# A change to a kernel

A Trainium2 kernel in Tile for eight cores. Each change is traced through the code before it is run; then its result is given, and at the end why.

## The inputs

From the reference program:

~~~python
D_MODEL = 2048
BATCH = 1
SEQ = 256
DEPTH = 1
D_MIX = D_MODEL
HEAD_DIM = 128
ATT_HEADS = (D_MIX // 2) // HEAD_DIM
D_ATT = ATT_HEADS * HEAD_DIM
D_RNN = D_MIX - D_ATT
RNN_BLOCKS = 8
RNN_BLOCK = D_RNN // RNN_BLOCKS
CONV_WIDTH = 4
LRU_C = 8.0
Q_BLOCK = 128
COL_Q = 0
COL_K = COL_Q + D_ATT
COL_V = COL_K + D_ATT
COL_F = COL_V + D_ATT
COL_RX = COL_F + ATT_HEADS
COL_RG = COL_RX + D_RNN
D_IN_PROJ = COL_RG + D_RNN
N_GROUPS = 4
EXPERTS_PER_GROUP = 8
N_EXPERTS = N_GROUPS * EXPERTS_PER_GROUP
TOP_K_INNER = 2
D_EXPERT = D_MODEL // 8
D_PLE = 256
FORGET_BIAS_INIT = 2.0
EPS = 1e-6
kernel_name = "hymba_fox_rglru_hmoe_layer"
~~~

The reference program's inputs, by name, type and shape, before any split over the cores:

~~~text
x: bfloat16 [1, 256, 2048]
p: bfloat16 [1, 1, 256, 256]
mix_norm: bfloat16 [1, 2048]
w_in: bfloat16 [1, 2048, 5128]
b_forget: bfloat16 [1, 8]
q_norm: bfloat16 [1, 128]
k_norm: bfloat16 [1, 128]
conv_w: bfloat16 [1, 4, 1024]
conv_b: bfloat16 [1, 1024]
w_rec_gate: bfloat16 [1, 8, 128, 128]
b_rec_gate: bfloat16 [1, 1024]
w_in_gate: bfloat16 [1, 8, 128, 128]
b_in_gate: bfloat16 [1, 1024]
lru_lambda: bfloat16 [1, 1024]
w_out: bfloat16 [1, 2048, 2048]
ffn_norm: bfloat16 [1, 2048]
w_router_group: bfloat16 [1, 2048, 4]
w_router_expert: bfloat16 [1, 2048, 32]
w_expert_gate: bfloat16 [1, 32, 2048, 256]
w_expert_up: bfloat16 [1, 32, 2048, 256]
w_expert_down: bfloat16 [1, 32, 256, 2048]
ple_norm: bfloat16 [1, 2048]
w_ple_gate: bfloat16 [1, 2048, 2048]
w_ple_up: bfloat16 [1, 256, 2048]
~~~

## The kernel

This version passes the check below. Parts that the changes do not touch are left out, as marked.

~~~python
import numpy as np
import concourse.bass as bass
from concourse import mybir
from concourse.replica_groups import get_cc_xor_peer_info, get_hbm_peer
RG = [list(range(8))]
BF = mybir.dt.bfloat16
FH = mybir.dt.float16
F32 = mybir.dt.float32
U32 = mybir.dt.uint32
I32 = mybir.dt.int32
AF = mybir.ActivationFunctionType
OP = mybir.AluOpType
AX = mybir.AxisListType
C8 = ("core_a", "core_b", "hbm")
SL = ("hbm", "core_a", "core_b")
EPS = 1e-6
MIX_SCALE = 1.0 / 64.0
CAP = 64
LIMIT = CAP
RW = 37
DEPTH = 4
LNEXP = "natural_log_exp_and_others"
EXPS = "exp_and_others"
# ... lines 24 to 27 left out
        "w_in": (None, "hbm", None),
        "conv_w": (None, None, C8),
        "conv_b": (None, C8),
        "w_rec_gate": (None, C8, None, None),
        "b_rec_gate": (None, C8),
        "w_in_gate": (None, C8, None, None),
        "b_in_gate": (None, C8),
        "lru_lambda": (None, C8),
        "w_out": (None, None, SL),
        "ffn_norm": (None, SL),
        "w_router_group": (None, SL, None),
        "w_router_expert": (None, SL, None),
        "ple_norm": (None, SL),
        "w_ple_gate": (None, None, SL),
        "w_ple_up": (None, None, SL),
    }
def col_slice(r):
    return (r % 2) * 4 + r // 2
def swap_with_pair(tc, nc, cc, dst, src, sem):
    for arm in tc.SwitchCoreId([mybir.EngineType.Pool], n=128):
        peer = get_hbm_peer(arm.pa)
        cc.remote_dma(dst, src, remote_sem=sem, pid=peer.peer_pid, routing_id=peer.peer_routing_id,
                      dma_engine_mask=peer.peer_dma_mask)
    cc.wait_inc(sem, 16, acquire=[dst])
def kernel(tc, ins, outs):
    nc = tc.nc
    ins = {k: v[tuple(slice(None) for _ in v.shape)] for k, v in ins.items()}
    out = outs[0]
    V, S, G, T = nc.vector, nc.scalar, nc.gpsimd, nc.tensor
    sync_dep = mybir.DependencyInfo(mybir.DependencyClass.Sync, mybir.DependencyReason.DATA)
    pid = nc.sync.partition_id()
    pidV = nc.vector.partition_id()
    pidG = nc.gpsimd.partition_id()
    with tc.sbuf_pool(name="w", bufs=1) as wp, tc.sbuf_pool(name="s", bufs=1) as sp, \
            tc.psum_pool(name="ps", bufs=1) as pp, \
            tc.manual_schedule():
        def ps(tag, shape, dt=F32, name=None):
            return pp.tile(shape, dt, tag=tag, name=name or ("ps_" + tag))
        def st(shape, dt=F32, name=None, tag=None):
            return sp.tile(shape, dt, name=name, tag=tag or name)
        mrall = wp.tile([128, 8, 256], FH, name="mrall")
        maall = wp.tile([128, 8, 256], FH, name="maall")
        rtall = wp.tile([128, 8, 2 * RW], F32, name="rtall")
        hall = [wp.tile([128, 8, 256], BF, name="hall%d" % t) for t in range(2)]
        yall = [wp.tile([128, 8, 256], BF, name="yall%d" % t) for t in range(2)]
        pall = [wp.tile([128, 8, 256], BF, name="pall%d" % t) for t in range(2)]
        pss = st([128, 8, 2], F32, "pss")
        rcs = st([128, 2], F32, "rcs")
        rcr = st([128, 2, 256], FH, "rcr")
        rcq = [st([128, 392], F32, "rcq%d" % t) for t in range(2)]
        bufs = [mrall, maall, rtall, pss, rcs, rcr] + hall + yall + pall + rcq
        with tc.collective(replica_groups=RG, shared_outs=[b[:] for b in bufs], sems=len(bufs) + 4) as cc:
            semi = iter(cc.sems)
            def gather(dst, src):
                s_ = next(semi)
                n = cc.remote_dma_broadcast_einops(dst, src, remote_sem=s_, repeat="R p f -> S p R f")
                return cc.wait_inc(s_, n, acquire=[dst])
            big = []
            def wload(o, i, after=None):
                d = nc.sync.dma_start(out=o, in_=i)
                if len(big) >= DEPTH:
                    tc.add_manual_dep(d.ins, big[-DEPTH].ins.name, sync_dep, reason="throttle")
                if after is not None:
                    tc.add_manual_dep(d.ins, after.ins.name, sync_dep, reason="exchange first")
                big.append(d)
                return d
            ld = nc.sync.dma_start
            S.preload_act_table_set(LNEXP)
            par = st([8, 128], BF, "par")
            ld(out=par[:], in_=ins["mix_norm"].rearrange("o (k p) -> (o k) p", p=128))
            xv = ins["x"][0].rearrange("(t p) c -> p t c", p=128)
            e0 = wp.tile([128, 4096], BF, name="e0", tag="A0")
            x_sb = e0[:, 0:2048].rearrange("p (t c) -> p t c", t=2)
            e0f = e0[:, 2048:4096].bitcast(F32)
            e2 = wp.tile([128, 2048], F32, name="e2", tag="A2")
            for q in range(2):
                ld(out=x_sb[:, :, q * 512:(q + 1) * 512], in_=xv[:, :, q * 512:(q + 1) * 512])
            par2 = st([32, 128], BF, "par2")
            par3 = st([16, 128], BF, "par3")
            V.memset(par2[:], 0.0)
            V.memset(par3[:], 0.0)
            wiv = ins["w_in"][0].rearrange("(k p) c -> p k c", p=128)
            W2 = wp.tile([128, 8, 512], BF, name="W2", tag="A3")
            W1 = wp.tile([128, 8, 776], BF, name="W1", tag="A4")
            wo = wp.tile([128, 16, 256], BF, name="wo", tag="A5")
            wrg = st([128, 128], BF, "wrg")
            wig = st([128, 128], BF, "wig")
            bfg = st([128, 8], BF, "bfg")
            gff = st([128, 256], BF, "gff")
            wr16 = st([128, 2, 36], BF, "wr16")
            p_sb = st([128, 2, 256], BF, "p_sb")
            wpu = st([128, 2, 256], BF, "wpu")
            qkn = st([128, 2], BF, "qkn")
            small = iter([
                (par2[0:1, :], ins["lru_lambda"]),
                (par2[1:5, :], ins["conv_w"][0]),
                (par2[5:6, :], ins["conv_b"]),
                (par2[6:7, :], ins["b_rec_gate"]),
                (par2[7:8, :], ins["b_in_gate"]),
                (W1[:, :, 768:776], wiv[:, :, 3072:3080]),
                (wrg[:], ins["w_rec_gate"][0, 0]),
                (wig[:], ins["w_in_gate"][0, 0]),
                (bfg[:], ins["b_forget"].to_broadcast([128, 8])),
                (par3[2:4, :], ins["ffn_norm"].rearrange("o (k p) -> (o k) p", p=128)),
                (par3[0:2, :], ins["ple_norm"].rearrange("o (k p) -> (o k) p", p=128)),
                (gff[:], ins["ffn_norm"].to_broadcast([128, 256])),
                (wr16[:, :, 0:4], ins["w_router_group"][0].rearrange("(k p) c -> p k c", p=128)),
                (wr16[:, :, 4:36], ins["w_router_expert"][0].rearrange("(k p) c -> p k c", p=128)),
                (qkn[:, 0:1], ins["q_norm"].rearrange("o p -> p o")),
                (qkn[:, 1:2], ins["k_norm"].rearrange("o p -> p o")),
            ])
            def sload(n):
                for _ in range(n):
                    o_i = next(small, None)
                    if o_i is not None:
                        ld(out=o_i[0], in_=o_i[1])
            pr256 = (pid // 2) * 256
            for kg in range(2):
                ks = slice(kg * 4, kg * 4 + 4)
                wload(W2[:, ks, 0:256], wiv[:, ks, bass.ds(pr256 + 3080, 256)])
                sload(1)
                wload(W2[:, ks, 256:512], wiv[:, ks, bass.ds(pr256 + 4104, 256)])
                sload(1)
            for kg in range(2):
                ks = slice(kg * 4, kg * 4 + 4)
                for c0, w0 in ((0, 0), (256, 1024), (512, 2048)):
                    wload(W1[:, ks, c0:c0 + 256], wiv[:, ks, bass.ds(pr256 + w0, 256)])
                    sload(1)
            wov = ins["w_out"][0].rearrange("(k p) c -> p k c", p=128)
            for kg in (2, 3, 0, 1):
                wload(wo[:, kg * 4:kg * 4 + 4, :], wov[:, kg * 4:kg * 4 + 4, :])
                sload(2)
            wgu, wd = [], []
            weg = ins["w_expert_gate"][0].rearrange("e (k p) f -> p e k f", p=128)
            weu = ins["w_expert_up"][0].rearrange("e (k p) f -> p e k f", p=128)
            wed = ins["w_expert_down"][0].rearrange("e (k p) d -> p e k d", p=128)
            wgu = [wp.tile([128, 16, 512], BF, name="wgu%d" % g) for g in range(4)]
            chunks = []
            for g in range(4):
                for kg in range(4):
                    ks = slice(kg * 4, kg * 4 + 4)
                    for h_, w_ in ((0, weg), (256, weu)):
                        chunks.append((wgu[g][:, ks, h_:h_ + 256], w_[:, bass.ds(pid + 8 * g, 1), ks, :].rearrange("p e k f -> p (e k) f")))
            def stream(n, after=None):
                for _ in range(n):
                    if chunks:
                        wload(*chunks.pop(0), after=after)
                        after = None
            stream(9)
            def warm(bank, n, cols=256):
                w_ps = ps(bank, [128, cols], F32, "w_ps")
                for _ in range(n):
                    T.matmul(w_ps[:], identh[:], ntri[:, 0:cols], start=True, stop=True)
            identf = st([128, 128], F32, "identf")
            G.memset(identf[:], 0.0)
            G.affine_select(out=identf[:], in_=identf[:], pattern=[[-1, 128]], compare_op=OP.not_equal,
                            fill=1.0, base=0, channel_multiplier=1)
            identb = st([128, 128], BF, "identb")
            G.tensor_copy(identb[:], identf[:])
            identh = st([128, 128], FH, "identh")
            G.tensor_copy(identh[:], identf[:])
            ntri = st([128, 256], FH, "ntri")
            G.memset(ntri[:], -1.0)
            G.affine_select(out=ntri[:], in_=ntri[:], pattern=[[1, 256]], compare_op=OP.is_ge,
                            fill=0.0, base=0, channel_multiplier=-1)
            epst = st([128, 1], F32, "epst")
            G.memset(epst[:], EPS)
            tiny = st([128, 1], F32, "tiny")
            G.memset(tiny[:], 1e-36)
            onesf = st([128, 128], F32, "onesf")
            G.memset(onesf[:], 1.0)
            maskb = st([128, 128], BF, "maskb")
            G.memset(maskb[:], 0.0)
            G.affine_select(out=maskb[:], in_=maskb[:], pattern=[[-1, 128]], compare_op=OP.is_ge,
                            fill=-1e30, base=0, channel_multiplier=1)
            stri = st([128, 128], BF, "stri")
            G.memset(stri[:], 1.0)
            G.affine_select(out=stri[:], in_=stri[:], pattern=[[1, 128]], compare_op=OP.is_gt,
                            fill=0.0, base=0, channel_multiplier=-1)
            onesb = st([128, 128], BF, "onesb")
            G.memset(onesb[:], 1.0)
            iota32 = st([128, 32], F32, "iota32")
            G.iota(iota32[:], pattern=[[1, 32]], base=0, channel_multiplier=0, allow_small_or_imprecise_dtypes=True)
            iota1 = st([128, CAP], FH, "iota1")
            G.iota(iota1[:], pattern=[[1, CAP]], base=1, channel_multiplier=0, allow_small_or_imprecise_dtypes=True)
            row16 = st([128, 1], I32, "row16")
            G.iota(row16[:], pattern=[[0, 1]], base=0, channel_multiplier=1)
            iopA = st([128, 16], F32, "iopA")
            G.iota(iopA[:], pattern=[[16, 16]], base=1, channel_multiplier=0, allow_small_or_imprecise_dtypes=True)
            goff = st([128, 4, 8], F32, "goff")
            G.iota(goff[:], pattern=[[CAP, 4], [0, 8]], base=0, channel_multiplier=0, allow_small_or_imprecise_dtypes=True)
            rt = st([128, 2, RW], F32, "rt")
            L = st([128, 2, 4 + RW], F32, "L")
            G.memset(L[:, :, 0:4], -1e30)
            xc = wp.tile([128, 2, 256], BF, name="xc")
            G.tensor_copy(xc[:], x_sb[:, :, bass.ds((pidG // 2) * 256, 256)])
            ownV, othV = pidV % 2, 1 - pidV % 2
            pidS = nc.scalar.partition_id()
            othS = 1 - pidS % 2
            pv_ps = ps("b2", [128, 8], BF, "pv_ps")
            T.transpose(pv_ps[:], par[:], identb[0:8, 0:8])
            wi_ps = ps("b4", [128, 128], F32, "wi_ps")
            for _ in range(10):
                T.matmul(wi_ps[:], identb[:], identb[:], start=True, stop=True)
            gmix = st([128, 8], F32, "gmix")
            V.tensor_copy(gmix[:], pv_ps[:])
            xhl = wp.tile([128, 2, 8, 256], FH, name="xhl", tag="A1")
            xh, xl = xhl[:, 0], xhl[:, 1]
            ss = st([128, 2], F32, "ss")
            ssm = st([128, 2], F32, "ssm")
            rstd = st([128, 2], F32, "rstd")
            sqb = wp.tile([128, 2, 1024], BF, name="sqb", tag="A6")
            sqj = st([128, 256], BF, "sqj")
            sqk = st([128, 128], BF, "sqk")
            rx_ps = ps("b4", [128, 2, 256], F32, "rx_ps")
            rg_ps = ps("b5", [128, 2, 256], F32, "rg_ps")
            tpx = {}
            def tp(j):
                tpx[j] = ps(("b0", "b1", "b6", "b7", "b2", "b3")[j % 6], [128, 256], BF, "tpx")
                for t in range(2):
                    T.transpose(tpx[j][:, t * 128:(t + 1) * 128], x_sb[:, t, j * 128:(j + 1) * 128], identb[:])
                S.activation(xh[:, j, :], tpx[j][:], AF.Copy, scale=gmix[:, j:j + 1])
            def tpl(j):
                V.scalar_tensor_tensor(out=xl[:, j, :], in0=tpx[j][:], scalar=gmix[:, j:j + 1], in1=xh[:, j, :],
                                       op0=OP.mult, op1=OP.subtract)
            for j in range(4):
                tp(j)
            V.scalar_tensor_tensor(out=sqb[:, 1, :], in0=x_sb[:, 1, :], scalar=1.0, in1=x_sb[:, 1, :], op0=OP.mult, op1=OP.mult,
                                   accum_out=ss[:, 1:2])
            S.activation(sqb[:, 0, :], x_sb[:, 0, :], AF.Square, accum_out=ss[:, 0:1])
            swap_with_pair(tc, nc, cc, rcs[:], ss[:], next(semi))
            tp(4)
            tp(5)
            warm("b5", 3)
            tpl(0)
            tp(6)
            tpl(1)
            tp(7)
            for j in range(2, 6):
                tpl(j)
            V.tensor_tensor(out=ssm[:], in0=ss[:], in1=rcs[:], op=OP.add)
            S.activation(rstd[:], ssm[:], AF.Ln, scale=1.0 / 2048, bias=epst[:])
            S.activation(rstd[:], rstd[:], AF.Exp, scale=-0.5)
            dg = []
            for t in range(2):
                d_ = e0f[:, 256 + 128 * t:384 + 128 * t]
                V.tensor_scalar(out=d_[:], in0=identf[:], scalar1=rstd[:, t:t + 1], scalar2=None, op0=OP.mult)
                dg.append(d_)
            for j in range(6, 8):
                tpl(j)
            def mm2(hd, k):
                T.matmul(rx_ps[:, hd, :], W2[:, k, hd * 128:hd * 128 + 128], xh[:, k, :], start=(k == 0), stop=(k == 7))
                T.matmul(rg_ps[:, hd, :], W2[:, k, 256 + hd * 128:384 + hd * 128], xh[:, k, :], start=(k == 0), stop=(k == 7))
            for k in range(8):
                mm2(0, k)
            pv2_ps = ps("b2", [128, 32], BF, "pv2_ps")
            rb_ps = ps("b7", [128, 256], F32, "rb_ps")
            for k in range(8):
                mm2(1, k)
            for t in range(2):
                T.matmul(rb_ps[:, t * 128:(t + 1) * 128], onesf[:], dg[t][:], start=True, stop=True)
            rrow = e0f[:, 0:256]
            S.copy(rrow[:], rb_ps[:])
            snr = e2[:, 0:256].bitcast(FH).rearrange("p (a b) -> p a b", a=2)
            V.tensor_tensor(out=snr[:, 0, :].unsqueeze(1), in0=rx_ps[:, bass.ds(othV, 1), :], in1=rrow[:].unsqueeze(1), op=OP.mult)
            V.tensor_tensor(out=snr[:, 1, :].unsqueeze(1), in0=rg_ps[:, bass.ds(othV, 1), :], in1=rrow[:].unsqueeze(1), op=OP.mult)
            swap_with_pair(tc, nc, cc, rcr[:], snr[:], next(semi))
            rxs = e2[:, 1296:1555]
            gs = e2[:, 1556:1812]
            V.memset(rxs[:, 0:3], 0.0)
            V.tensor_tensor(out=rxs[:, 3:259].unsqueeze(1), in0=rx_ps[:, bass.ds(ownV, 1), :], in1=rrow[:].unsqueeze(1), op=OP.mult)
            V.tensor_tensor(out=gs[:].unsqueeze(1), in0=rg_ps[:, bass.ds(ownV, 1), :], in1=rrow[:].unsqueeze(1), op=OP.mult)
            T.transpose(pv2_ps[:], par2[:], identb[0:32, 0:32])
            pv = st([128, 32], F32, "pv")
            V.tensor_copy(pv[:], pv2_ps[:])
            lam = pv[:, 0:1]
            spt = st([128, 4], F32, "spt")
            S.activation(spt[:, 0:1], lam, AF.Abs)
            S.activation(spt[:, 1:2], spt[:, 0:1], AF.Exp, scale=-1.0)
            S.activation(spt[:, 2:3], spt[:, 1:2], AF.Ln, bias=1.0)
            S.preload_act_table_set(EXPS)
            V.tensor_scalar(out=spt[:, 3:4], in0=lam, scalar1=-1.0, scalar2=0.0, op0=OP.mult, op1=OP.max)
            hb = st([128, 2], F32, "hb")
            V.tensor_scalar(out=hb[:], in0=pv[:, 6:8], scalar1=0.5, scalar2=None, op0=OP.mult)
            kh = st([128, 2], F32, "kh")
            V.tensor_tensor(out=kh[:, 0:1], in0=spt[:, 2:3], in1=spt[:, 3:4], op=OP.add)
            V.tensor_scalar(out=kh[:, 1:2], in0=kh[:, 0:1], scalar1=-4.0, scalar2=None, op0=OP.mult)
            V.tensor_scalar(out=kh[:, 0:1], in0=kh[:, 0:1], scalar1=4.0, scalar2=None, op0=OP.mult)
            qk_p = [ps(("b0", "b2")[t], [128, 512], F32, "qk_p%d" % t) for t in range(2)]
            vf_p = [ps(("b1", "b3")[t], [128, 264], F32, "vf_p%d" % t) for t in range(2)]
            snq = [e2[:, 512 + 392 * t:904 + 392 * t] for t in range(2)]
            def mm1(t, k):
                ts = slice(t * 128, (t + 1) * 128)
                T.matmul(qk_p[t][:], xh[:, k, ts], W1[:, k, 0:512], start=(k == 0), stop=False)
                T.matmul(vf_p[t][:], xh[:, k, ts], W1[:, k, 512:776], start=(k == 0), stop=False)
                T.matmul(qk_p[t][:], xl[:, k, ts], W1[:, k, 0:512], start=False, stop=(k == 7))
                T.matmul(vf_p[t][:, 256:264], xl[:, k, ts], W1[:, k, 768:776], start=False, stop=(k == 7))
            def qkview(ap, w):
                return ap.rearrange("p (j h c) -> p j h c", j=2, c=128)[:, :, bass.ds(w, 1), :]
            sent = {}
            def send_qkv(t):
                S.activation(snq[t][:, 0:256].rearrange("p (j h c) -> p j h c", j=2, h=1), qkview(qk_p[t][:], othS), AF.Copy, scale=rstd[:, t:t + 1])
                V.tensor_scalar(out=snq[t][:, 256:384], in0=vf_p[t][:, bass.ds(othV * 128, 128)], scalar1=rstd[:, t:t + 1], scalar2=None, op0=OP.mult)
                sent[t] = V.tensor_scalar(out=snq[t][:, 384:392], in0=vf_p[t][:, 256:264], scalar1=rstd[:, t:t + 1], scalar2=None, op0=OP.mult)
                return swap_with_pair(tc, nc, cc, rcq[t][:], snq[t][:], next(semi))
            for k in range(8):
                mm1(0, k)
            V.tensor_tensor(out=rxs[:, 3:259], in0=rxs[:, 3:259], in1=rcr[:, 0, :], op=OP.add)
            y = st([128, 256], F32, "y", "T0")
            V.tensor_scalar(out=y[:], in0=rxs[:, 3:259], scalar1=pv[:, 4:5], scalar2=pv[:, 5:6], op0=OP.mult, op1=OP.add)
            for j in range(3):
                V.scalar_tensor_tensor(out=y[:], in0=rxs[:, j:j + 256], scalar=pv[:, 1 + j:2 + j], in1=y[:], op0=OP.mult, op1=OP.add)
            V.tensor_tensor(out=gs[:], in0=gs[:], in1=rcr[:, 1, :], op=OP.add)
            gsc = st([128, 256], F32, "gsc", "T6")
            G.tensor_scalar(out=gsc[:], in0=gs[:], scalar1=0.5 * MIX_SCALE, scalar2=None, op0=OP.mult)
            y16 = st([128, 256], FH, "y16")
            S.copy(y16[:], y[:])
            gt_ps = ps("b6", [128, 2, 256], F32, "gt_ps")
            T.matmul(gt_ps[:, 0, :], wrg[:], y16[:], start=True, stop=True)
            T.matmul(gt_ps[:, 1, :], wig[:], y16[:], start=True, stop=True)
            send_qkv(0)
            g2 = e0f[:, 512:768]
            g3 = e0f[:, 768:1024]
            th = st([128, 2, 256], F32, "th", "U0")
            av = st([128, 256], F32, "av", "T1")
            t2 = st([128, 256], F32, "t2", "T2")
            S.activation(g2[:], gs[:], AF.Square)
            S.activation(th[:, 0, :], gt_ps[:, 0, :], AF.Tanh, scale=0.5, bias=hb[:, 0:1])
            S.activation(t2[:], th[:, 0, :], AF.Tanh, scale=kh[:, 0:1], bias=kh[:, 0:1])
            S.activation(av[:], th[:, 0, :], AF.Exp, scale=kh[:, 1:2], bias=kh[:, 1:2])
            V.tensor_scalar(out=g3[:], in0=g2[:], scalar1=0.044715, scalar2=1.0, op0=OP.mult, op1=OP.add)
# ... lines 359 to 384 left out
            PT = st([128, 3, 128], FH, "PT")
# ... lines 386 to 417 left out
            def logits(b):
                kk = 128 * (b + 1)
                lg = ps("b%d" % b, [128, kk], F32, "lg%d" % b)
                for i in range(2):
                    T.matmul(lg[:], lfh[:, 0, i:i + 1].to_broadcast([128, 128]), ntri[:, 0:kk], start=(i == 0), stop=False)
                T.matmul(lg[:, b * 128:kk], identb[:], maskb[:], start=False, stop=False)
                if b == 1:
                    for i in range(2):
                        T.matmul(lg[:, 128:256], lfh[:, 1, i:i + 1].to_broadcast([128, 128]), ntri[:, 0:128], start=False, stop=False)
                T.matmul(lg[:], qT[:, b * 128:(b + 1) * 128], kT[:, 0:kk], start=False, stop=True)
                return lg
# ... lines 429 to 433 left out
            def soft_max(b, lg):
                V.tensor_reduce(out=nm[b][:], in_=lg[:], axis=AX.X, op=OP.max, negate=True)
            def soft_exp(b, lg):
                S.activation(pr[b][:], lg[:], AF.Exp, bias=nm[b][:], accum_out=rs[b][:])
            def soft_div(b):
                V.reciprocal(ri[b][:], rs[b][:])
                V.tensor_scalar(out=ph[b][:], in0=pr[b][:], scalar1=ri[b][:], scalar2=None, op0=OP.mult)
                return ph[b]
            def attend(b, ph):
                pt_ps = ps("b6", [128, b + 1, 128], FH, "pt_ps%d" % b)
                for j in range(b + 1):
                    T.transpose(pt_ps[:, j, :], ph[:, j * 128:(j + 1) * 128], identh[:])
                S.copy(PT[:, b, :], pt_ps[:, 0, :])
                if b == 1:
                    V.tensor_copy(PT[:, 2, :], pt_ps[:, 1, :])
                at_ps = ps("b7", [128, 128], F32, "at_ps%d" % b)
                T.matmul(at_ps[:], vt[:, 0, :], PT[:, b, :], start=True, stop=(b == 0))
                if b == 1:
                    T.matmul(at_ps[:], vt[:, 1, :], PT[:, 2, :], start=False, stop=True)
                return V.tensor_scalar(out=ma[:, b * 128:(b + 1) * 128], in0=at_ps[:], scalar1=MIX_SCALE, scalar2=None, op0=OP.mult)
# ... lines 454 to 480 left out
            def out_rnn(rr):
                for r in rr:
                    for j in range(2):
                        T.matmul(hoT[j][:], wo[:, 8 + r, j * 128:(j + 1) * 128], mrall[:, r, :], start=(r == 0), stop=False)
# ... lines 485 to 519 left out
            def router(j, t):
                T.matmul(rl_ps[t][:, 0:36], hT[:, j, t * 128:(t + 1) * 128], wrf[:, j, :], start=(j == 0), stop=(j == 1))
# ... lines 522 to 546 left out
            for g in range(4):
                a = wp.tile([128, 2, 2048], BF, name="wd%d" % g, tag="A%d" % g)
# ... lines 549 to 554 left out
            wpg = wp.tile([128, 16, 256], BF, name="wpg", tag="A4")
            def ple_loads():
                wload(p_sb[:], ins["p"][0, 0].rearrange("(t p) c -> p t c", p=128), after=y_ready[0])
                wload(wpu[:], ins["w_ple_up"][0].rearrange("(k p) c -> p k c", p=128))
            def wpg_load(E, k0, k1, after):
                d = E.dma_start(out=wpg[:, k0:k1, :], in_=ins["w_ple_gate"][0].rearrange("(k p) c -> p k c", p=128)[:, k0:k1, :])
                if after is not None:
                    tc.add_manual_dep(d.ins, after.ins.name, sync_dep, reason="exchange first")
# ... lines 563 to 569 left out
            gmx = st([128, 2, 8], F32, "gmx")
            gix = st([128, 2, 8], U32, "gix")
            gne = st([128, 2, 4], F32, "gne")
            ge = st([128, 2, 4], F32, "ge")
            em = st([128, 2, 32], F32, "em")
            mx = st([128, 2, 8], F32, "mx")
            ix = st([128, 2, 8], U32, "ix")
            O = st([128, 2, 2, 32], F32, "O", "T8")
            sel = st([128, 2, 32], BF, "sel")
# ... lines 579 to 598 left out
            a_.append(lambda: V.tensor_tensor(out=sel[:], in0=O[:, :, 0, :], in1=O[:, :, 1, :], op=OP.add))
            b_.append(lambda: V.tensor_scalar(out=r1x[:], in0=L[:, :, 40:41], scalar1=EPS, scalar2=None, op0=OP.add))
            b_.append(lambda: V.tensor_scalar(out=r1[:].bitcast(U32), in0=r1x[:].bitcast(U32), scalar1=1, scalar2=None, op0=OP.logical_shift_right))
            b_.append(lambda: V.tensor_scalar(out=r1[:].bitcast(I32), in0=r1[:].bitcast(I32), scalar1=-1.0, scalar2=float(0x5F3759DF), op0=OP.mult, op1=OP.add))
            for _ in range(2):
                b_.append(lambda: V.tensor_tensor(out=r1t[:], in0=r1[:], in1=r1[:], op=OP.mult))
# ... lines 605 to 641 left out
            cmax = st([1, 1], F32, "cmax")
            over = st([1, 1], I32, "over")
            den = st([128, 2], F32, "den")
            w12 = st([128, 2, 2], F32, "w12")
# ... lines 646 to 675 left out
            xg = wp.tile([128, 16, 256], BF, name="xg", tag="A6")
# ... lines 677 to 690 left out
            ScT = wp.tile([128, 2, 8, 256], BF, name="ScT", tag="A5")
            def slot_weights():
                ws_ps = ps("b3", [128, 256], F32, "ws_ps")
                for t in range(2):
                    T.matmul(ws_ps[:], wl[:, t:t + 1].to_broadcast([128, 128]), S01[:, t, :], start=(t == 0), stop=(t == 1))
                S.copy(wsl[:], ws_ps[:])
            sc16 = mrall
            def select_bcast():
                sc_ps = ps("b0", [128, 256], F32, "sc_ps")
                for t in range(2):
                    T.matmul(sc_ps[:, t * 128:(t + 1) * 128], slx[:, t], identh[:], start=True, stop=True)
                S.copy(sc16[:, 0, :], sc_ps[:])
            def select_t(a0, a1):
                for a in range(a0, a1):
                    V.tensor_scalar(out=ScT[:, a // 8, a % 8, :], in0=sc16[:, 0, :], scalar1=iopA[:, a:a + 1], scalar2=None, op0=OP.is_equal)
            def gateup(g):
                gs_ = slice(g * CAP, (g + 1) * CAP)
                ga, up = [ps((("b2", "b3") if g == 1 else ("b4", "b5"))[i], [128, 2, CAP], F32, "gu%d%d" % (g, i)) for i in range(2)]
                def half(o, m0, mm=(0, 1)):
                    for m in mm:
                        for k in range(16):
                            T.matmul(o[:, m, :], wgu[g][:, k, (m0 + m) * 128:(m0 + m + 1) * 128], xg[:, k, gs_], start=(k == 0), stop=(k == 15))
                if g == 0:
                    first = [k for k in range(16) if k % 8 < 6]
                    for o, m in ((ga, 0), (up, 2)):
                        for k in first:
                            T.matmul(o[:, 0, :], wgu[g][:, k, m * 128:(m + 1) * 128], xg[:, k, gs_], start=(k == 0), stop=False)
                    for o, m in ((ga, 0), (up, 2)):
                        for k in (6, 7, 14, 15):
                            T.matmul(o[:, 0, :], wgu[g][:, k, m * 128:(m + 1) * 128], xg[:, k, gs_], start=False, stop=(k == 15))
                    half(ga, 0, (1,))
                    slot_weights()
                else:
                    half(ga, 0)
                tg = st([128, 2, CAP], F32, "tg%d" % g, "tg%d" % (g % 2))
                S.activation(tg[:], ga[:], AF.Tanh, scale=0.5)
                V.scalar_tensor_tensor(out=tg[:], in0=tg[:], scalar=1.0, in1=ga[:], op0=OP.add, op1=OP.mult)
                V.tensor_tensor(out=tg[:], in0=tg[:], in1=wsl[:, gs_].unsqueeze(1).to_broadcast([128, 2, CAP]), op=OP.mult)
                half(up, 2, (1,) if g == 0 else (0, 1))
                hd = st([128, 2, CAP], BF, "hid%d" % g)
                V.tensor_tensor(out=hd[:], in0=tg[:], in1=up[:], op=OP.mult)
                hid.append(hd)
            y_ready = {}
            def down(pr_, chs):
                for ch in chs:
                    yo = yb[pr_].rearrange("p (a i h c) -> p h a i c", a=2, i=2, h=2)[:, ch // 2, ch % 2]
                    parts = [(ps("b%d" % ch, [128, 512], F32, "dn"), slice(0, 512))] if ch < 3 else [(ps(b_, [128, 256], F32, "dn"), slice(h * 256, h * 256 + 256)) for h, b_ in enumerate(("b3", ("b1", "b0")[pr_]))]
                    for dn, hs_ in parts:
                        for ft in range(2):
                            for q in range(2):
                                g = 2 * pr_ + q
                                T.matmul(dn[q * 64:(q + 1) * 64, :], hid[g][:, ft, :], wd[g][:, ft, ch * 512 + hs_.start:ch * 512 + hs_.stop], start=(ft == 0), stop=(ft == 1))
                    if ch == 3:
                        S.copy(yo[:, 0], parts[0][0][:])
                        y_ready[pr_] = V.tensor_copy(yo[:, 1], parts[1][0][:])
                    elif ch in ((1, ), (0, 2))[pr_]:
                        S.copy(yo, dn[:].rearrange("p (i c) -> p i c", i=2))
                    else:
                        V.tensor_copy(yo, dn[:].rearrange("p (i c) -> p i c", i=2))
                if chs[-1] == 3:
                    n = cc.remote_dma_broadcast_einops(yall[pr_][:], yb[pr_].rearrange("p (s c) -> p s c", s=8), remote_sem=semy[pr_],
                                                        rearrange="R (a b) S c -> S (R b) a c", sizes={"a": 8, "b": 16})
                    cc.wait_inc(semy[pr_], n, acquire=[yall[pr_][:]])
            gateup(0)
            ybt = wp.tile([128, 2, 2048], BF, name="ybt", tag="wgu0")
            yb = [ybt[:, i, :] for i in range(2)]
            semy = [next(semi), next(semi)]
            select_bcast()
            gateup(1)
            select_t(0, 6)
            EN = mybir.EngineType
            isover = nc.values_load(over[0:1, 0:1], engines=(EN.PE, EN.Activation, EN.DVE, EN.SP, EN.Pool), min_val=0, max_val=1)
            gateup(2)
            select_t(6, 11)
            down(0, (0, 1))
            gateup(3)
            down(0, (2, 3))
            ple_loads()
            wpg_load(nc.sync, 0, 2, None)
            with tc.If(isover != 0, preferred_fallthrough_block=False):
                big_ = wp.tile([128, 8192], BF, name="ovf", tag="wgu3")
                hnT = big_[:, 0:4096].rearrange("p (k t) -> p k t", k=16)
                wdx = big_[:, 4096:4608].rearrange("p (k c) -> p k c", k=2)
                hdT = big_[:, 4608:5120].rearrange("p (m t) -> p m t", m=2)
                hid_ = big_[:, 5120:5632].rearrange("p (t c) -> p t c", t=2)
                tgx = big_[:, 6144:7168].bitcast(F32).rearrange("p (t c) -> p t c", t=2)
                dgr = big_[:, 7168:7424].bitcast(FH).rearrange("p (t c) -> p t c", t=2)
                wov = big_[:, 7424:7552].bitcast(F32).rearrange("p (t e) -> p t e", t=2)
                wf = big_[:, 7552:7680].bitcast(F32).rearrange("p (t e) -> p t e", t=2)
                wf2 = big_[:, 7680:7808].bitcast(F32).rearrange("p (t e) -> p t e", t=2)
                wcur = big_[:, 7808:7812].bitcast(F32).rearrange("p (t e) -> p t e", t=2)
                wx = wp.tile([128, 16, 512], BF, name="wx", tag="wgu1")
                gx = [ps("b%d" % t, [128, 512], F32, "gx") for t in range(2)]
                tr_ps = [ps("b%d" % (2 + jj), [128, 256], F32, "tr_ps") for jj in range(2)]
                hT_ps = ps("b4", [128, 2, 256], BF, "hT_ps")
                for t in range(2):
                    V.tensor_scalar(out=dgr[:, t, :], in0=identh[:], scalar1=r1[:, t, :], scalar2=None, op0=OP.mult)
                    V.tensor_scalar(out=wf[:, t, :], in0=O[:, t, 0, :], scalar1=w12[:, t, 0:1], scalar2=None, op0=OP.mult)
                    V.scalar_tensor_tensor(out=wf2[:, t, :], in0=O[:, t, 1, :], scalar=w12[:, t, 1:2], in1=wf[:, t, :], op0=OP.mult, op1=OP.add)
                V.scalar_tensor_tensor(out=wov[:], in0=pm[:], scalar=LIMIT + 0.5, in1=wf2[:], op0=OP.is_gt, op1=OP.mult)
                for r in range(8):
                    for jj in range(2):
                        for t in range(2):
                            T.matmul(tr_ps[jj][:, t * 128:(t + 1) * 128], hall[t][:, r, jj * 128:(jj + 1) * 128], dgr[:, t, :], start=True, stop=True)
                        V.tensor_copy(hnT[:, 2 * col_slice(r) + jj, :], tr_ps[jj][:])
                own = (pid % 2) * 1024 + (pid // 2) * 256
                ov3 = st([1, 3, 32], F32, "ov3", "T0")
                ebf = st([1, 2], F32, "ebf", "T1")
                ebi = st([1, 2], I32, "ebi", "T2")
                V.tensor_scalar(out=ov3[:, 0], in0=cntS[:], scalar1=LIMIT + 0.5, scalar2=None, op0=OP.is_gt)
                V.tensor_scalar(out=ov3[:, 1], in0=iota32[0:1, :], scalar1=-1.0, scalar2=32.0, op0=OP.mult, op1=OP.add)
                V.tensor_scalar(out=ov3[:, 2], in0=iota32[0:1, :], scalar1=1.0, scalar2=None, op0=OP.add)
                V.tensor_tensor(out=ov3[:, 1:3], in0=ov3[:, 1:3], in1=ov3[:, 0:1].to_broadcast([1, 2, 32]), op=OP.mult)
                V.tensor_reduce(out=ebf[:], in_=ov3[:, 1:3], axis=AX.X, op=OP.max)
                V.tensor_scalar(out=ebf[:, 0:1], in0=ebf[:, 0:1], scalar1=-1.0, scalar2=32.0, op0=OP.mult, op1=OP.add)
                V.tensor_copy(ebi[:], ebf[:])
                ends = [nc.values_load(ebi[0:1, i:i + 1], engines=(EN.PE, EN.Activation, EN.DVE, EN.SP, EN.Pool), min_val=i, max_val=31 + i) for i in range(2)]
                with tc.For_i(ends[0], ends[1], 1) as e:
                    ld(out=wx[:, :, 0:256], in_=weg[:, bass.ds(e, 1), :, :].rearrange("p o k c -> p (o k) c"))
                    ld(out=wx[:, :, 256:512], in_=weu[:, bass.ds(e, 1), :, :].rearrange("p o k c -> p (o k) c"))
                    ld(out=wdx[:], in_=wed[:, bass.ds(e, 1), :, bass.ds(own, 256)].rearrange("p o k c -> p (o k) c"))
                    V.tensor_copy(wcur[:], wov[:, :, bass.ds(e, 1)])
                    for t in range(2):
                        for k in range(16):
                            T.matmul(gx[t][:], hnT[:, k, t * 128:(t + 1) * 128], wx[:, k, :], start=(k == 0), stop=(k == 15))
                        S.activation(tgx[:, t, :], gx[t][:, 0:256], AF.Tanh, scale=0.5)
                        V.scalar_tensor_tensor(out=tgx[:, t, :], in0=tgx[:, t, :], scalar=1.0, in1=gx[t][:, 0:256], op0=OP.add, op1=OP.mult)
                        V.scalar_tensor_tensor(out=hid_[:, t, :], in0=tgx[:, t, :], scalar=wcur[:, t, :], in1=gx[t][:, 256:512], op0=OP.mult, op1=OP.mult)
                        for m in range(2):
                            T.transpose(hT_ps[:, m, t * 128:(t + 1) * 128], hid_[:, t, m * 128:(m + 1) * 128], identb[:])
                    V.tensor_copy(hdT[:], hT_ps[:])
                    for j in range(2):
                        for m in range(2):
                            T.matmul(moT[j][:], wdx[:, m, j * 128:(j + 1) * 128], hdT[:, m, :], start=False, stop=False)
            down(1, (0,))
            select_t(11, 16)
            down(1, (1, 2, 3))
            for k0, k1 in ((2, 4), (4, 8), (8, 12), (12, 14)):
                wpg_load(nc.scalar, k0, k1, y_ready[1])
            def combine(pr_, j):
                for a in range(8):
                    T.matmul(moT[j][:], yall[pr_][:, a, j * 128:(j + 1) * 128], ScT[:, pr_, a, :], start=False, stop=(pr_ == 1 and a == 7))
            combine(0, 0)
            combine(0, 1)
            pT = st([128, 2, 256], BF, "pT")
            pT_ps = ps("b3", [128, 2, 256], BF, "pT_ps")
            for t in range(2):
                for j in range(2):
                    T.transpose(pT_ps[:, j, t * 128:(t + 1) * 128], p_sb[:, t, j * 128:(j + 1) * 128], identb[:])
            S.copy(pT[:], pT_ps[:])
            tail = wp.tile([128, 2, 256], F32, name="tail", tag="A6")
            h2T = tail[:]
            h2sq = st([128, 2, 256], BF, "h2sq", "T6")
            for j in range(2):
                combine(1, j)
            pu = st([128, 2, 256], F32, "pu")
            pu_ps = ps("b1", [128, 2, 256], F32, "pu_ps")
            for t in range(2):
                for j in range(2):
                    T.matmul(pu_ps[:, t, :], pT[:, j, t * 128:(t + 1) * 128], wpu[:, j, :], start=(j == 0), stop=(j == 1))
            for j in range(2):
                pay = st([128, 256], BF, "pay%d" % j, "T%d" % (4 + j))
                S.activation(pay[:], moT[j][:], AF.Copy, scale=pv3[:, j:j + 1])
                gather(pall[j][:], pay[:])
                S.activation(h2sq[:, j, :], moT[j][:], AF.Square, scale=2048 ** -0.5)
                V.tensor_copy(h2T[:, j, :], moT[j][:])
            pgs = [ps("b%d" % (4 + t), [128, 256], F32, "pg%d" % t) for t in range(2)]
            def ple(j, t, rr, start=False, stop=False):
                for i, r in enumerate(rr):
                    T.matmul(pgs[t][:], pall[j][:, r, t * 128:(t + 1) * 128], wpg[:, 2 * col_slice(r) + j, :], start=(start and i == 0), stop=(stop and i == len(rr) - 1))
            S.mul(pu[:], pu_ps[:], 0.5)
            h2_ps = ps("b0", [128, 2, 256], F32, "h2_ps")
            ss_ps = ps("b2", [128, 2], F32, "ss_ps")
            for j in range(2):
                if j == 1:
                    warm("b3", 3)
                    for t in range(2):
                        for j in range(2):
                            T.matmul(ss_ps[:, t:t + 1], h2sq[:, j, t * 128:(t + 1) * 128], onesb[:, 0:1], start=(j == 0), stop=(j == 1))
                    ss2 = st([128, 2], F32, "ss2")
                    ssd = V.tensor_scalar(out=ss2[:], in0=ss_ps[:], scalar1=EPS / 8, scalar2=None, op0=OP.add)
                    gather(pss[:], ss2[:])
                    wpg_load(nc.sync, 14, 16, ssd)
                for t in range(2):
                    T.transpose(h2_ps[:, t, j * 128:(j + 1) * 128], h2T[:, j, t * 128:(t + 1) * 128], identf[:])
            late = [r for r in range(8) if col_slice(r) >= 7]
            soon = [r for r in range(8) if col_slice(r) < 7]
            ple(0, 0, soon, start=True)
            ple(0, 1, soon[:4], start=True)
            ple(1, 0, soon)
            ple(0, 0, late)
            ple(1, 0, late, stop=True)
            ple(0, 1, soon[4:])
            ple(1, 1, soon)
            ple(0, 1, late)
            ple(1, 1, late, stop=True)
            s3x = st([128, 2], F32, "s3x")
            s3t = st([128, 2], F32, "s3t")
            s3 = st([128, 2], F32, "s3")
            V.tensor_reduce(out=s3x[:], in_=pss[:].rearrange("p r t -> p t r"), axis=AX.X, op=OP.add)
            V.tensor_scalar(out=s3[:].bitcast(U32), in0=s3x[:].bitcast(U32), scalar1=1, scalar2=None, op0=OP.logical_shift_right)
            V.tensor_scalar(out=s3[:].bitcast(I32), in0=s3[:].bitcast(I32), scalar1=-1.0, scalar2=float(0x5F3759DF), op0=OP.mult, op1=OP.add)
            s3y = st([128, 2], F32, "s3y")
            V.tensor_tensor(out=s3t[:], in0=s3[:], in1=s3[:], op=OP.mult)
            V.tensor_scalar(out=s3y[:], in0=s3[:], scalar1=0.1875, scalar2=None, op0=OP.mult)
            V.tensor_tensor(out=s3t[:], in0=s3t[:], in1=s3x[:], op=OP.mult)
            V.scalar_tensor_tensor(out=s3t[:], in0=s3t[:], scalar=-10.0 / 3, in1=s3t[:], op0=OP.add, op1=OP.mult)
            V.scalar_tensor_tensor(out=s3[:], in0=s3t[:], scalar=5.0, in1=s3y[:], op0=OP.add, op1=OP.mult)
            fin = [b_[:].bitcast(BF) for b_ in (mrall, maall)]
            tts = [st([128, 256], F32, "tt%d" % t, "qs%d" % t) for t in range(2)]
            for t in range(2):
                S.activation(tts[t][:], pgs[t][:], AF.Tanh, scale=s3[:, t:t + 1])
                V.scalar_tensor_tensor(out=tts[t][:], in0=tts[t][:], scalar=1.0, in1=pu[:, t, :], op0=OP.add, op1=OP.mult)
                V.tensor_tensor(out=fin[t][:, 0, :], in0=tts[t][:], in1=h2_ps[:, t, :], op=OP.add)
            semf = [next(semi) for _ in range(4)]
            for arm in tc.SwitchCoreId([mybir.EngineType.Pool, mybir.EngineType.SP], n=128):
                rank = arm.logical % 8
                for i in range(4):
                    part = fin[i // 2][i % 2 * 64:i % 2 * 64 + 64]
                    if rank:
                        to = get_cc_xor_peer_info(arm.logical, rank)
                        cc.remote_dma(part[:, col_slice(rank), :], part[:, 0, :], remote_sem=semf[i], pid=to.peer_pid, routing_id=to.peer_routing_id,
                                      dma_engine_mask=to.peer_dma_mask)
                    else:
                        n = sum(bin(get_cc_xor_peer_info(arm.logical + r, r).peer_dma_mask).count("1") for r in range(1, 8))
                        cc.wait_inc(semf[i], n, acquire=[part])
                        nc.sync.dma_start(out=out[0, i * 64:i * 64 + 64, :], in_=part.rearrange("p s c -> p (s c)"))
~~~

## The check

Each version is built for the chip and then run in the instruction-level simulator with its race detector on. The run must end, and the outputs must be finite and agree with the reference within bounds. A version can fail by a data race, a semaphore race, a deadlock, NaN or inf, wrong values, a read of memory that it has not written, or a refusal by the build. The simulator fills memory that was never written with NaN and refuses most reads of bytes that still belong to an earlier tile. Tile gives a tile its slot at its first write; tiles of one tag take their slots in the order in which the code first writes them, while other ready work may be reordered; a deadlock over slots is found when the kernel is built.

## Change 1, to the kernel above

~~~diff
--- before.py
+++ after.py
@@ -885,17 +885,9 @@
             ple(0, 1, late)
             ple(1, 1, late, stop=True)
             s3x = st([128, 2], F32, "s3x")
-            s3t = st([128, 2], F32, "s3t")
             s3 = st([128, 2], F32, "s3")
             V.tensor_reduce(out=s3x[:], in_=pss[:].rearrange("p r t -> p t r"), axis=AX.X, op=OP.add)
-            V.tensor_scalar(out=s3[:].bitcast(U32), in0=s3x[:].bitcast(U32), scalar1=1, scalar2=None, op0=OP.logical_shift_right)
-            V.tensor_scalar(out=s3[:].bitcast(I32), in0=s3[:].bitcast(I32), scalar1=-1.0, scalar2=float(0x5F3759DF), op0=OP.mult, op1=OP.add)
-            s3y = st([128, 2], F32, "s3y")
-            V.tensor_tensor(out=s3t[:], in0=s3[:], in1=s3[:], op=OP.mult)
-            V.tensor_scalar(out=s3y[:], in0=s3[:], scalar1=0.1875, scalar2=None, op0=OP.mult)
-            V.tensor_tensor(out=s3t[:], in0=s3t[:], in1=s3x[:], op=OP.mult)
-            V.scalar_tensor_tensor(out=s3t[:], in0=s3t[:], scalar=-10.0 / 3, in1=s3t[:], op0=OP.add, op1=OP.mult)
-            V.scalar_tensor_tensor(out=s3[:], in0=s3t[:], scalar=5.0, in1=s3y[:], op0=OP.add, op1=OP.mult)
+            G.tensor_scalar(out=s3[:], in0=s3x[:], scalar1=-0.5, scalar2=0.5, op0=OP.pow, op1=OP.mult)
             fin = [b_[:].bitcast(BF) for b_ in (mrall, maall)]
             tts = [st([128, 256], F32, "tt%d" % t, "qs%d" % t) for t in range(2)]
             for t in range(2):
~~~

### Trace

1. There is one hunk, after the `ple` matmuls. It drops tiles `s3t` and `s3y` (tags equal to their names) and seven Vector instructions: a shift, an integer affine, two products, a scale and two fused polynomial steps. It adds one `G.tensor_scalar(out=s3[:], in0=s3x[:], scalar1=-0.5, scalar2=0.5, op0=OP.pow, op1=OP.mult)`. The buffers are `s3x` and `s3`, each [128, 2] fp32 in SBUF. No PSUM bank, semaphore from `semi`, loop or index changes.

2. What value did the removed block give? The shift and the magic constant 0x5F3759DF form a seed y near x^-0.5. Then t = y·y·x, t becomes t·(t − 10/3), and the result is (t + 5)·0.1875·y. That is half of y·(15 − 10t + 3t²)/8, because 0.375·5 = 15/8, 0.375·10/3 = 10/8 and 0.375/2 = 0.1875. At the exact root t = 1, so 1 − 10/3 + 5 = 8/3, and 8/3·0.1875 = 0.5. The old `s3` was therefore 0.5·x^-0.5.

3. What does the new instruction give? With op0 as pow and scalar1 = -0.5, the first stage is in0^-0.5; op1 multiplies by 0.5. For x = 4 it gives 0.25, and the old formula at its limit gives 0.25 as well. Swapped operands would give (-0.5)^x, but throughout the kernel the tensor is the left operand: `op0=OP.mult, op1=OP.subtract` in `tpl` yields product minus in1, and `OP.is_gt` compares in0 with the scalar. The factor of 0.5 is still needed, since the consumer is `AF.Tanh, scale=s3[:, t:t + 1]`, the half-argument form of a sigmoid, beside `S.mul(pu[:], pu_ps[:], 0.5)`.

4. Can the base be zero or negative, giving inf or NaN? Each core sends `ss2 = ss_ps + EPS / 8`, where `ss_ps` sums squares scaled by 2048^-0.5 twice, that is 1/2048 each. The reduction over r adds eight such terms, so x is the mean square plus 1e-6. It is at least 1e-6, and the result is at most about 500. The base is positive and finite.

5. Are the operands legal on the Pool engine? `s3x` and `s3` come from `st`, which is the SBUF pool `sp`; the Trainium skill's PSUM page bars GpSimd from PSUM only, and no PSUM operand is present. Both sides are fp32, both scalars are immediates, and all 128 partitions start at 0. The kernel already runs a two-immediate-capable form on this engine: `G.tensor_scalar(out=gsc[:], ...)`. Whether pow is accepted there is not stated by the Trainium skill; this is the remaining uncertainty about the build.

6. Is the chain ordered across engines? The old chain was Vector to Vector to Scalar. Now Vector writes `s3x`, Pool reads it and writes `s3`, and Scalar reads `s3`. All three are tile accesses, so Tile tracks the two read-after-write edges and generates their semaphores. The manual schedule keeps the written order, and that order puts writer before reader in both cases. No hand-written wait went away with the removed lines.

7. Does the Pool queue close a cycle? Earlier on it stand the exchange calls, including `gather(pss[:], ss2[:])`; later come the final `remote_dma` calls under `SwitchCoreId`. The new instruction waits for the reduce, the reduce waits for `pss`, and `pss` depends on sends issued earlier in the program. The later sends need `fin`, which needs `s3`. All edges point forward.

8. Are neighbours on Pool affected? The next Pool work reads `fin`, written by Vector, not `s3`. Pool cores are not synchronised with each other, but this operation reads and writes the same partitions, and Scalar waits on completion. A shared-port conflict with Vector only stalls.

9. Who else uses the dropped names? No printed line reads `s3t` or `s3y` after the hunk; the last reader was the deleted `s3` write. `s3` is now first written whole by Pool before `tts` reads it, and `s3x` is written whole by the reduce. Space shrinks by two small tiles.

10. Weighing: values match, and every edge runs forward. The riskiest new access is the Pool read of `s3x` with pow; the Vector reduce on `s3x[:]` just above orders and fills it. The only residual doubt is a build refusal of pow on this engine. The forecast is a pass.

Verdict before the run: it passes the check (chance of passing: 88 in 100).

### Result

The version was refused by the build.

~~~text
AssertionError: tensor_scalar on nc.gpsimd: op0=pow and op1=mult must each be one of bypass, add, subtract, mult, max, min, is_equal, is_gt, is_ge, is_le, is_lt, the Pool engine's TENSOR_SCALAR op set (neuron-cc: NCC_IXCG966 "Instruction engine check failed (Pool)"; a bit-vector op pair is a Vector-engine-only form there, NCC_IBIR766). not_equal and the bit-vector ops run on nc.vector.tensor_scalar; divide, pow, mod and abs_max on neither engine's tensor_scalar
~~~

## Trying a fix

The build message names the one line that the change adds, `G.tensor_scalar(..., op0=OP.pow, op1=OP.mult)`. Its list for Pool holds mult but not pow, so `op0` is the fault; it adds that pow runs on neither engine's tensor_scalar, so moving the line to Vector would not help. Step 5 left this open as a doubt. No other printed line uses pow. A repair has to supply x^-0.5 by allowed operations and keep the removed bit-trick block out. The kernel already forms `rstd` by `AF.Ln` and then `AF.Exp` with scale -0.5: exp(-0.5 ln x) = x^-0.5. The same pair on `s3x`, whose values are at least 1e-6 because eight EPS / 8 terms are summed, fits here. Pool keeps the multiplication by 0.5, giving 0.25 for x = 4.

~~~diff
--- before.py
+++ after.py
@@ -888,5 +888,9 @@
             s3 = st([128, 2], F32, "s3")
             V.tensor_reduce(out=s3x[:], in_=pss[:].rearrange("p r t -> p t r"), axis=AX.X, op=OP.add)
-            G.tensor_scalar(out=s3[:], in0=s3x[:], scalar1=-0.5, scalar2=0.5, op0=OP.pow, op1=OP.mult)
+            S.preload_act_table_set(LNEXP)
+            S.activation(s3[:], s3x[:], AF.Ln)
+            S.activation(s3[:], s3[:], AF.Exp, scale=-0.5)
+            S.preload_act_table_set(EXPS)
+            G.tensor_scalar(out=s3[:], in0=s3[:], scalar1=0.5, scalar2=None, op0=OP.mult)
             fin = [b_[:].bitcast(BF) for b_ in (mrall, maall)]
             tts = [st([128, 256], F32, "tt%d" % t, "qs%d" % t) for t in range(2)]
~~~

Pool now gets only mult, in the form that `gsc` already uses, and Ln and Exp are printed Scalar forms. The edges run Vector, Scalar, Pool, Scalar, all forward and tracked through `s3x` and `s3`; no space is added. The new risks are another use of the two table preloads, placed after the If block, and the activation error, which is small against the bf16 output. A pass is likely. Chance of passing: 88 in 100.

The patched version passed the check.

The run confirms that the root by `AF.Ln` and `AF.Exp` builds and that the values and the order hold; the patched version was not run on a chip. The patch cures the fault. It gives up the single instruction and the root on Pool, which keeps only the halving. `scale=4.0` in the `AF.Ln` line could carry that factor too, untested. No run tested the two preloads alone.

## Why change 1 failed

The rule that decides is the message's: each op of a Pool `tensor_scalar` must be in that instruction's own op set on that engine, and the build checks this before values, order or space matter. Before the change, the root of `s3x` was taken wholly on Vector, with a shift, an integer affine, products and polynomial steps, so no power op was asked of any engine.

On a chip. The build refuses this version, so no program exists and nothing reaches a chip.

The trace in hindsight. Step 5 reached the right place, calling pow on Pool "the remaining uncertainty about the build", yet step 10 weighed that doubt lightly and its forecast of a pass was false. The support offered was `G.tensor_scalar(out=gsc[:], ...)`, called "a two-immediate-capable form". That line has `scalar2=None` and `op0=OP.mult`: it shows one immediate and a multiply on Pool, and nothing about pow.

The printed kernel gave a warning. No printed line uses `OP.pow`, and the seeds of both `r1` and `s3` are made by hand with a shift and the constant 0x5F3759DF. An op new to the printed kernel, on an engine with a narrower op set, deserved more weight.

The formula in step 2, the factor 0.5 in step 3 and the lower bound of 1e-6 in step 4 recount correctly. The patched version keeps the Vector reduce, Scalar's read of `s3` for the Tanh and the Pool write just before it, and its run reports no ordering fault, which fits steps 6 and 7.

To carry over. When a change puts an ALU op into a Pool `tensor_scalar`, check that exact op against the op set of that instruction on that engine; another op running in the same call form proves nothing for it.
